# A change to a kernel

A Trainium2 kernel in Tile. Each change is traced through the code before it is run; then its result is given, and at the end why.

## The inputs

From the reference program:

~~~python
D_MODEL = 1024
BATCH = 1
SEQ = 256
DEPTH = 2
GRID_W = 64
CTX_LEN = 256
EPS = 1e-6
GLA_HEADS = 4
GLA_DK = 64
GLA_DV = 128
GLA_GATE_RANK = 16
GLA_GATE_NORM = 16.0
GLA_CHUNK = 64
MLA_HEADS = 4
MLA_NOPE = 128
MLA_ROPE = 64
MLA_V = 128
MLA_Q_RANK = 256
MLA_KV_RANK = 128
MLA_SCALE = (MLA_NOPE + MLA_ROPE) ** -0.5
ROPE_BASE = 10000.0
Q_BLOCK = 128
GLA_QK_W = GLA_HEADS * GLA_DK
GLA_V_W = GLA_HEADS * GLA_DV
MLA_V_W = MLA_HEADS * MLA_V
D_MIX = GLA_V_W + MLA_V_W
IN_PARTS = (('gla_q', GLA_QK_W), ('gla_k', GLA_QK_W), ('gla_v', GLA_V_W),
            ('gla_gf', GLA_GATE_RANK), ('gla_gb', GLA_GATE_RANK), ('gla_r', GLA_V_W),
            ('mla_cq', MLA_Q_RANK), ('mla_ckv', MLA_KV_RANK), ('mla_kr', MLA_ROPE))
D_IN = sum(w for _, w in IN_PARTS)
ALL_PARTS = tuple(n for n, _ in IN_PARTS)
CTX_STATE_PARTS = ('gla_k', 'gla_v', 'gla_gf', 'gla_gb', 'mla_ckv', 'mla_kr')
D_FF_DENSE = 2816
N_EXPERTS = 8
TOP_K = 2
D_FF_EXPERT = 3584
N_MOE = DEPTH // 2
def setup_inputs(seed: int = 0) -> dict:
    key = jax.random.key(seed)
    ks = iter(jax.random.split(key, 32))
    nrm = lambda shape, scale: jax.random.normal(next(ks), shape, jnp.float32) * scale
    gain = lambda shape: 1.0 + 0.02 * jax.random.normal(next(ks), shape, jnp.float32)
    D = D_MODEL
    return {
        'x': nrm((BATCH, SEQ, D), 1.0),
        'c': nrm((BATCH, D), 1.0),
        'ctx': nrm((BATCH, CTX_LEN, D), 1.0),
        'c_ctx': nrm((D,), 1.0),
        'w_mod': nrm((DEPTH, D, 6 * D), 0.5 * D ** -0.5),
        'b_mod': nrm((DEPTH, 6 * D), 0.02),
        'ln1_g': gain((DEPTH, D)),
        'ln2_g': gain((DEPTH, D)),
        'w_in': nrm((DEPTH, D, D_IN), D ** -0.5),
        'w_gla_g2': nrm((DEPTH, 2, GLA_GATE_RANK, GLA_QK_W), GLA_GATE_RANK ** -0.5),
        'b_gla_g2': nrm((DEPTH, 2, GLA_QK_W), 0.1),
        'gla_norm_g': gain((DEPTH, GLA_DV)),
        'mla_q_norm_g': gain((DEPTH, MLA_Q_RANK)),
        'w_uq': nrm((DEPTH, MLA_Q_RANK, MLA_HEADS * (MLA_NOPE + MLA_ROPE)), MLA_Q_RANK ** -0.5),
        'mla_kv_norm_g': gain((DEPTH, MLA_KV_RANK)),
        'w_ukv': nrm((DEPTH, MLA_KV_RANK, MLA_HEADS * (MLA_NOPE + MLA_V)), MLA_KV_RANK ** -0.5),
        'w_out': nrm((DEPTH, D_MIX, D), D_MIX ** -0.5),
        'ffn_w_gate': nrm((N_DENSE, D, D_FF_DENSE), D ** -0.5),
        'ffn_w_up': nrm((N_DENSE, D, D_FF_DENSE), D ** -0.5),
        'ffn_w_down': nrm((N_DENSE, D_FF_DENSE, D), D_FF_DENSE ** -0.5),
        'router_w': nrm((N_MOE, D, N_EXPERTS), D ** -0.5),
        'exp_w_gate': nrm((N_MOE, N_EXPERTS, D, D_FF_EXPERT), D ** -0.5),
        'exp_w_up': nrm((N_MOE, N_EXPERTS, D, D_FF_EXPERT), D ** -0.5),
        'exp_w_down': nrm((N_MOE, N_EXPERTS, D_FF_EXPERT, D), D_FF_EXPERT ** -0.5),
        'final_norm_g': gain((D,)),
    }
def setup_inputs(seed=0):
    import zlib
    import numpy as np
    out = dict(_drawn_inputs(seed))
    spreads = {}
    factors = {'ln1_g': 4.993,
     'ln2_g': 4.263,
     'b_gla_g2': 4.007,
     'gla_norm_g': 6.498,
     'mla_q_norm_g': 8.0,
     'mla_kv_norm_g': 8.0,
     'final_norm_g': 2.855}
    for name, (base, spread) in spreads.items():
        noise = np.random.default_rng([zlib.crc32(name.encode()), seed]).standard_normal(out[name].shape)
        drawn = base * np.exp(spread * noise) if base else spread * noise
        out[name] = jnp.asarray(drawn.astype(out[name].dtype))
    for name, factor in factors.items():
        out[name] = (out[name] * factor).astype(out[name].dtype)
    return out
~~~

## The kernel

This version passes the check below. Parts that the changes do not touch are left out, as marked.

~~~python
from contextlib import ExitStack
import numpy as np
import concourse.bass as bass
import concourse.tile as tile
from concourse import mybir
from concourse._compat import with_exitstack
F32 = mybir.dt.float32
F32R = mybir.dt.float32r
U8 = mybir.dt.uint8
U32 = mybir.dt.uint32
I32 = mybir.dt.int32
AF = mybir.ActivationFunctionType
ALU = mybir.AluOpType
AX = mybir.AxisListType
PSUM = bass.MemoryType.PSUM
P = 128
KD = 8
EPS = 1e-6
BS = [64, 32, 16, 8, 4, 2, 1]
NLEV = len(BS)
SCALE = 192.0 ** -0.5
FT0 = 22
PARTS = [(0, 8), (8, 8), (16, 6)]
NE = 8
NCH = 7
LOGEXP = "natural_log_exp_and_others"
(C_O32, C_ID, C_BC, C_ONE, C_S32, C_M256, C_M128, C_PERM, C_DUP, C_DUPS, C_COS, C_SIN, C_END) = (
    0, 32, 160, 672, 800, 832, 864, 896, 1024, 1152, 1280, 1536, 1792)
M_TRI, M_IOTA, M_FOLD, M_SLOT, M_TURN, M_END = 0, 128, 488, 496, 500, 508
NS, MORE = 96, 1
V_BM, V_LN1, V_LN2, V_FIN, V_GLA, V_QN, V_KVN, V_C, V_END = 0, 96, 112, 128, 136, 138, 142, 144, 160
G_TM, G_KM, G_MK, G_END = 0, 1920, 2176, 2560
Q_W, K_W, E_W = 64 * NLEV, 64 * (NLEV - 1), 960
@with_exitstack
def backbone(ctx: ExitStack, tc: tile.TileContext, io, out, dbg=None, upto="all"):
    nc = tc.nc
    dbg = dbg or {}
    def dump(name, ap):
        if name in dbg:
            nc.sync.dma_start(dbg[name], ap)
    def pool(stack, name, bufs=1, **kw):
        return stack.enter_context(tc.tile_pool(name=name, bufs=bufs, reuse_waits="tile", **kw))
# ... lines 43 to 47 left out
    def bank(name, tag="pj"):
        return ps.tile([P, 512], F32, tag=tag, name=name, bufs=2)
    def log_exp_set():
        tc.keep_in_program_order(nc.scalar.preload_act_table_set(LOGEXP))
    log_exp_set()
    vec = cst.tile([P, V_END], F32, name="vec")
    nc.sync.dma_start(vec, io["vecs"])
    cf = cst.tile([P, C_END], F32, name="cf")
    nc.sync.dma_start(cf[:, :C_ID], io["cst"][:, :C_ID])
    ident = cf[:, C_ID:C_ID + P]
    one = cst.tile([P, 1], F32, name="one")
    nc.vector.memset(one, 1.0)
    eps = cst.tile([P, 1], F32, name="eps")
    nc.vector.memset(eps, EPS)
    def x_tile(name):
        return xp.tile([P, KD, 512], F32, tag="x", name=name)
    modT = [cst.tile([P, 48, 2], F32, name=f"modT{i}") for i in range(2)]
    nc.gpsimd.memset(modT[1], 0.0)
    lnneg = cst.tile([P, 40], F32, name="lnneg")
    nc.vector.tensor_scalar(lnneg, vec[:, V_LN1:V_GLA], -0.5, None, op0=ALU.mult)
    gneg = cst.tile([P, 8], F32, name="gneg")
    nc.vector.tensor_scalar(gneg, vec[:, V_GLA:V_C], -0.5, None, op0=ALU.mult)
    cs = cst.tile([P, KD, 38], F32, name="cs")
    nc.gpsimd.memset(cs, 0.0)
    sg = cst.tile([P, 16], F32, name="sg")
    def log_sigmoid(o, x):
        nc.scalar.activation(o, x, AF.Abs)
        nc.scalar.activation(o, o, AF.Exp, scale=-1.0)
        nc.scalar.activation(o, o, AF.Ln, bias=one)
        nc.vector.scalar_tensor_tensor(o, x, 0.0, o, op0=ALU.min, op1=ALU.subtract)
# ... lines 78 to 81 left out
    def mm3(o, ah, al, bh, bl, first, last):
        nc.tensor.matmul(o, ah, bh, start=first, stop=False)
        nc.tensor.matmul(o, ah, bl, start=False, stop=False)
        pe_last[:] = [nc.tensor.matmul(o, al, bh, start=False, stop=last).ins]
    def split(src, hi, lo, eng=None):
        nc.scalar.activation(hi, src, AF.Copy)
        (eng or nc.vector).tensor_sub(lo, src, hi.bitcast(F32))
    def rstd_of(ms, n, tp, tag, preload=False):
        ln = tp.tile([P, n], F32, tag="n1", name=f"ln_{tag}", bufs=1)
# ... lines 91 to 95 left out
        y = tp.tile([P, n], F32, tag="n2", name=f"y_{tag}", bufs=1)
        moe_in["exp"] = nc.scalar.activation(y, ln, AF.Exp, scale=-0.5).ins
        a = tp.tile([P, n], F32, tag="n1", name=f"a_{tag}", bufs=1)
        nc.vector.scalar_tensor_tensor(a, ms, EPS, y, op0=ALU.add, op1=ALU.mult)
        nc.vector.tensor_mul(a, a, y)
        r = tp.tile([P, n], F32, tag="n3", name=f"r_{tag}", bufs=1)
        nc.vector.scalar_tensor_tensor(r, a, -3.0, y, op0=ALU.add, op1=ALU.mult)
        return r
    def token_sums(sq, nt, n, col, tag):
        q = n // 4
        st_ = bank(f"st_{tag}", "t0")[:, :q]
        for k in range(nt):
            s = sq(k)
            for j in range(4):
                nc.tensor.matmul(st_[32 * j:32 * j + 32], cf[:, col:col + 32], s[:, q * j:q * j + q],
                                 start=k == 0, stop=k == nt - 1)
        return st_
    def token_rs(st_, tp, tag, preload=False):
        q = st_.shape[1]
        rq = rstd_of(st_, q, tp, tag, preload)
        bc = bank(f"ms_{tag}", "t0")[:, :4 * q]
        for j in range(4):
            nc.tensor.matmul(bc[:, q * j:q * j + q], cf[:, C_BC + P * j:C_BC + P * j + P], rq, start=True, stop=True)
        return bc
    def x_sums(xT, tag, sq):
        def square(k):
            s = sq(k)
            if k % 2:
                nc.scalar.activation(s, xT[:, k], AF.Square)
            else:
                nc.vector.tensor_mul(s, xT[:, k], xT[:, k])
            return s
        return token_sums(square, KD, 512, C_O32, tag)
    def x_rs(st_, r, tp, tag, preload=False):
        nc.scalar.activation(r, token_rs(st_, tp, tag, preload), AF.Copy)
        return r
    def scales(layer, which, later=False):
        a = cst.tile([P, 8, 2], F32, tag="A", name=f"A{layer}{which}", bufs=2)
# ... lines 134 to 136 left out
        def fill_in(h):
            nc.vector.scalar_tensor_tensor(a[:, h], m[:, o + 8 + h.start:o + 8 + h.stop, :], 1.0,
                                           ln[:, h, None].to_broadcast([P, 4, 2]), op0=ALU.add, op1=ALU.mult)
# ... lines 140 to 144 left out
    def hl_tiles(name):
        hi = [hm.tile([P, 4, 512], F32R, tag="hi", name=f"{name}hi{i}", bufs=2) for i in range(2)]
        lo = [hm.tile([P, 4, 512], F32R, tag="lo", name=f"{name}lo{i}", bufs=2) for i in range(2)]
        def at(tiles):
            get = lambda k: tiles[k // 4][:, k % 4]
            get.whole = tiles
            return get
        return at(hi), at(lo)
    def modulated(xT, n, rs, a, b, hi, lo, tp, tag, ks=range(KD)):
        for k in ks:
            f = tp.tile([P, 512], F32, tag="f", name=f"f_{tag}{k}", bufs=5)
# ... lines 156 to 172 left out
    glc = pool(pre, "glc")
    stream = pool(pre, "stream")
    def raw_tile(shape, name):
        return stream.tile(shape, F32, tag="raw", name=name, bufs=2)
    def w_split(src, n, name, eng=None, shape=None):
        hi = stream.tile([P, KD, P], F32R, tag="whi", name=f"{name}h", bufs=2)[:, :n]
        lo = stream.tile([P, KD, P], F32R, tag="wlo", name=f"{name}l", bufs=2)[:, :n]
        if shape:
            hi, lo = (v.rearrange("p (j k) c -> p j k c", **shape) for v in (hi, lo))
        split(src, hi, lo, eng)
        return hi, lo
    def mod_turn(m, chunks):
        layer, c = chunks[0]
        pm = stream.tile([P, 512], F32, tag="pm", name=f"pm{layer}_{c}", bufs=1)
        nc.scalar.activation(pm, m, AF.Copy)
        for s in range(4):
            pe_last[:] = [nc.tensor.transpose(m[:, s * P:(s + 1) * P], pm[:, s * P:(s + 1) * P], ident).ins]
        n = 2 * len(chunks)
        red = stream.tile([P, 4, 8], F32, tag="red", name=f"red{layer}_{c}", bufs=1)[:, :, :n]
        nc.vector.tensor_reduce(red, m.rearrange("p (s j r) -> p s r j", s=4, j=4)[:, :, :n, :], axis=AX.X, op=ALU.add)
        for i, (layer, c) in enumerate(chunks):
# ... lines 194 to 196 left out
    def mod_group(chunks, src=None, tag="pj"):
        m = bank(f"mod{chunks[0][0]}_{chunks[0][1]}", tag)
        big = src is not None
        for i, (layer, c) in enumerate(chunks):
            at = 6 - 2 * i
            for h in range(2 if big else 4):
                n = 4 if big else 2
                raw = (src or stream).tile([P, n, 512], F32, tag="rm", name=f"rm{layer}_{c}_{h}", bufs=None if big else 2)
                w = io["w_mod"][layer, c]
                if big:
                    nc.sync.dma_start(raw.rearrange("p (h j) f -> p h j f", h=2),
# ... lines 208 to 210 left out
                for j in range(n):
                    k = n * h + j
                    g = k % 4
                    ins = nc.tensor.matmul(m[32 * g:32 * g + 32, :], cs[:, k, at:at + 32], raw[:, j, :],
                                           start=i == 0 and k < 4, stop=i == len(chunks) - 1 and k >= 4)
            pe_last[:] = [ins.ins]
            yield
        mod_turn(m, chunks)
        yield
    def mod_sums(groups, src, tp):
        for items in groups:
            sums = {}
            for layer, c in dict.fromkeys(i[:2] for i in items):
                vs = [v for l_, c_, v in items if (l_, c_) == (layer, c)]
                for h in range(2):
                    raw = src.tile([P, 4, 512], F32, tag="rm", name=f"rm{layer}_{c}_{h}", bufs=None)
                    nc.sync.dma_start(raw.rearrange("p (h j) f -> p h j f", h=2),
                                      io["w_mod"][layer, c, 2 * h:2 * h + 2].rearrange("h p j f -> p h j f"))
                    for j in range(4):
                        k = 4 * h + j
                        for v in vs:
                            by = cs[:, k, 6 + v:7 + v]
                            if k == 0:
                                sums[layer, c, v] = tp.tile([P, 512], F32, tag="msum", name=f"ms{layer}_{c}_{v}", bufs=4)
                            o = sums[layer, c, v]
                            if k == 0:
                                nc.vector.tensor_scalar(o, raw[:, j, :], by, None, op0=ALU.mult)
                            else:
                                nc.vector.scalar_tensor_tensor(o, raw[:, j, :], by, o, op0=ALU.mult, op1=ALU.add)
                        yield
            layer, c, _ = items[0]
            m = bank(f"mod{layer}_{c}")
            for g, i in enumerate(items):
                nc.tensor.matmul(m[32 * g:32 * g + 32, :], cf[:, C_ONE:C_ONE + 32], sums[i], start=True, stop=True)
            pm = stream.tile([P, 512], F32, tag="pm", name=f"pm{layer}_{c}", bufs=1)
            nc.scalar.activation(pm, m, AF.Copy)
            for s in range(4):
                nc.tensor.transpose(m[:, s * P:(s + 1) * P], pm[:, s * P:(s + 1) * P], ident)
            turned = m.rearrange("p (s g r) -> p g s r", s=4, g=4)
            for g, (layer, c, v) in enumerate(items):
                b = V_BM + 48 * layer + 4 * c
                nc.vector.tensor_add(modT[layer][:, 4 * c:4 * c + 4, v], turned[:, g, :, 0], vec[:, b:b + 4])
            yield
    def mod_chunks(layer, groups, src=None):
        for g in groups:
            yield from mod_group([(layer, c) for c in g], src)
    def drain(steps):
        for _ in steps:
            pass
    xT = x_tile("x0")
    for h in range(2):
        nc.sync.dma_start(xT[:, 4 * h:4 * h + 4], io["xT"][:, 4 * h:4 * h + 4])
    nc.sync.dma_start(cf[:, C_ID:C_ONE], io["cst"][:, C_ID:C_ONE])
    rs0 = glc.tile([P, 512], F32, tag="tmr", name="rs0", bufs=1)
    boot = ExitStack()
    start = boot.enter_context(tc.tile_pool(name="start", bufs=6, side=SIDE_R, reuse_waits="tile"))
    x_rs(x_sums(xT, "l0", lambda k: start.tile([P, 512], F32, tag="sq", name=f"sq0{k}", bufs=2)), rs0, start, "l0")
    drain(mod_group([(0, 0), (0, 2)], start, "t2"))
    w_first = []
    def load_first(i):
        w_first.append(raw_tile([P, 2, KD, P], f"rw0_{2 * i}"))
        nc.sync.dma_start(w_first[i], io["w_in"][0, i].rearrange("p (j k c) -> p j k c", j=2, c=P))
    load_first(0)
    tmr = glc.tile([P, 2, E_W], F32R, tag="tmr", name="tmr", bufs=1)
    kmr = glc.tile([P, 2, P], F32R, name="kmr")
    mask = glc.tile([P, 6, 64], U8, name="mask")
    def gla_constants(tp):
        raw = tp.tile([P, G_KM], F32, tag="gcr", name="gcr", bufs=1)
        nc.sync.dma_start(raw, io["gcst"][:, G_TM:G_KM])
        nc.gpsimd.tensor_copy(tmr.rearrange("p a b -> p (a b)"), raw)
        raw = tp.tile([P, G_KM], F32, tag="gcr", name="gcr2", bufs=1)[:, :G_END - G_KM]
        nc.sync.dma_start(raw, io["gcst"][:, G_KM:])
        nc.gpsimd.tensor_copy(kmr.rearrange("p a b -> p (a b)"), raw[:, :G_MK - G_KM])
        nc.gpsimd.tensor_copy(mask.rearrange("p a b -> p (a b)"), raw[:, G_MK - G_KM:])
    def layer_mix(layer, xT, x_src, fill, end, begun=None):
        ctx_on = layer == 0
        NQ = 512 if ctx_on else 256
        with ExitStack() as ll:
# ... lines 289 to 291 left out
            w2 = act.tile([P, 512], F32, tag="w2", name="w2", bufs=1)
            nc.sync.dma_start(w2[64:97], io["w2"][:, layer])
            kc = act.tile([P, 512], F32, tag="kc", name="kc", bufs=1)
            cq = act.tile([P, 2, 512], F32, name="cq")
            ckv = act.tile([P, 512], F32, name="ckv")
# ... lines 297 to 299 left out
            def proj_first():
                oo = [bank(f"pj0_{t}", ("pj", "t1")[t // 2]) for t in range(4)]
                def cut(p_, i):
                    hi, lo = w_split(w_first[p_][:, :, 4 * i:4 * i + 4], KD, f"w0_{p_}{i}", shape=dict(j=2))
                    return [(hi[:, j], lo[:, j]) for j in range(2)]
                def part(w, ts_, i, js):
                    for j in js:
                        k = 4 * i + j
                        for t in ts_:
                            hi, lo = w[t % 2 if len(w) == 2 else t]
                            mm3(oo[t], hi[:, j, :], lo[:, j, :], hhi(k), hlo(k), k == 0, k == KD - 1)
                def ordered(f, *args):
                    with tc.issue_after(pe_last[0]):
                        f(*args)
# ... lines 314 to 331 left out
                def rest():
                    part(w, range(4), 1, range(4))
                    yield from oo
# ... lines 335 to 384 left out
            o = next(first) if first else proj(0, 512)
            nc.scalar.activation(kc[0:96, :], o[0:96, :], AF.Copy)
            for t in range(1, 5):
                which = (t - 1) // 2
                n = 512 if which == 0 else NQ
                o = next(first) if first and t < 4 else proj(t, n)
                sc = 0.125 if which else 1.0
                if t % 2:
                    nc.scalar.activation(kq[:, which, 0, :n], o, AF.Copy, scale=sc)
                else:
                    nc.vector.tensor_scalar(kq[:, which, 1, :n], o, sc, None, op0=ALU.mult)
            if layer == 0:
                nc.sync.dma_start(cf[:, C_ONE:], io["cst"][:, C_ONE:])
                with tc.tile_pool(name="gcr", bufs=1, reuse_waits="tile") as gcr:
                    gla_constants(gcr)
# ... lines 400 to 405 left out
            with ExitStack() as gl:
                g1p = pool(gl, f"gla{layer}")
                *gates, cross = gla_states(layer, g1p, tmp, kq, vt, kc, w2)
                go = g1p.tile([P, 4, NQ], F32, name=f"go{layer}")
                def latents(i):
                    o = proj(9 + i if i else 5, NQ if i else 512)
                    if i:
                        nc.scalar.activation(cq[:, i - 1, :NQ], o, AF.Copy)
                    else:
                        nc.scalar.activation(ckv, o, AF.Copy)
                        norm_kv()
                    if i == 2:
                        norm_q()
                def sq_of(src, n, tag):
                    s = tmp.tile([P, n], F32, tag="sq", name=f"sq_{tag}", bufs=2)
                    nc.scalar.activation(s, src, AF.Square)
                    return s
                def norm_kv():
                    st_ = token_sums(lambda k: sq_of(ckv, 512, f"ck{layer}"), 1, 512, C_M128, f"ck{layer}")
                    r = token_rs(st_, tmp, f"ck{layer}")
                    nc.vector.scalar_tensor_tensor(ckv, ckv, gneg[:, 6 + layer:7 + layer], r, op0=ALU.mult, op1=ALU.mult)
                def norm_q():
                    st_ = token_sums(lambda k: sq_of(cq[:, k, :NQ], NQ, f"cq{layer}{k}"), 2, NQ, C_M256, f"cq{layer}")
                    r = token_rs(st_, tmp, f"cq{layer}")
                    for k in range(2):
                        g = gneg[:, 2 + 2 * layer + k:3 + 2 * layer + k]
                        nc.vector.scalar_tensor_tensor(cq[:, k, :NQ], cq[:, k, :NQ], g, r, op0=ALU.mult, op1=ALU.mult)
                def out_gate(h):
                    o = proj(12 + h, NQ)
                    s = tmp.tile([P, NQ], F32, tag="f", name=f"sr{layer}_{h}", bufs=2)
                    log_sigmoid(s, o)
                    nc.scalar.activation(s, s, AF.Exp)
                    nc.vector.tensor_mul(go[:, h, :], o, s)
                work = [lambda i=i: latents(i) for i in range(3)] + [lambda h=h: out_gate(h) for h in range(4)]
                ts_ = (2, 3, 0, 1) if ctx_on else (0, 1)
                late, prep = [], None
                for n, t in enumerate(ts_):
                    late.append(gla_tile(layer, t, g1p, tmp, kq, vt, *gates, cross))
                    for w in (work[4 * n:4 * n + 4] if ctx_on else work[7 * n:7 * n + 7]):
                        w()
                        next(fill, None)
                        next(fill, None)
                    if n == 1:
                        mhi, mlo = hl_tiles(f"m{layer}")
                    if n == len(ts_) - 2:
                        prep = mla_queries(layer, NQ, g1p, tmp, act, kc, cq)
                    while n and late:
                        late.pop(0)(go, mhi, mlo)
                drain(fill)
                xT = x_tile(f"xr{layer}")
                nc.sync.dma_start(xT[:, :, :NQ], x_src)
# ... lines 457 to 463 left out
            for t in range(KD):
                w_t = io["w_out"][layer, t // 2]
                if t < 2:
                    raw = stream.tile([P, 1, KD, P], F32, tag="rm", name=f"ro{layer}_{t}", bufs=2)
                    nc.sync.dma_start(raw, w_t[:, t:t + 1])
                elif t % 2 == 0:
# ... lines 470 to 473 left out
                    elif t == 4:
                        raw = glc.tile([P, 2, KD, P], F32, tag="tmr", name=f"ro{layer}_{t}", bufs=1)
# ... lines 476 to 494 left out
    def mla_queries(layer, NQ, m1, tmp, act, kc, cq):
        wuq = raw_tile([P, 2, 768], f"wuq{layer}")
        nc.sync.dma_start(wuq, io["w_uq"][layer])
        wukv = raw_tile([P, 2, 4, P], f"wukv{layer}")
        nc.sync.dma_start(wukv, io["w_ukv"][layer])
        cosT, sinT = cf[:, C_COS:C_COS + 256], cf[:, C_SIN:C_SIN + 256]
        def rope(dst, sw, tag):
            t = tmp.tile([P, 512], F32, tag="f", name=f"rp{layer}{tag}", bufs=2)[:, :256]
            nc.vector.tensor_mul(t, sw, sinT)
            nc.vector.tensor_mul(dst, dst, cosT)
            nc.vector.tensor_add(dst, dst, t)
        def whole(name):
            return tmp.tile([P, 512], F32, tag="f", name=f"{name}{layer}", bufs=2)
# ... lines 508 to 528 left out
        def queries(h):
            qn = m1.tile([P, 512], F32, tag="eq", name=f"qn{h}", bufs=2)[:, :NQ]
            o = bank(f"qn{layer}_{h}")[:, :NQ]
            for k in range(2):
                nc.tensor.matmul(o, wuq[:, k, 128 * h:128 * h + 128], cq[:, k, :NQ], start=k == 0, stop=k == 1)
            nc.scalar.activation(qn, o, AF.Copy)
            qa = m1.tile([P, 2, 512], F32R, tag="kz", name=f"qa{h}", bufs=2)[:, :, :NQ]
            o = bank(f"qa{layer}_{h}")[:, :NQ]
            nc.tensor.matmul(o, wukv[:, 0, h], qn, start=True, stop=True)
            split(o, qa[:, 0], qa[:, 1])
            return qa[:, 0], qa[:, 1]
        return kr, qr, queries, wukv
    def hi_lo(tp, hi_tag, lo_tag, n, name, lo_tp=None):
        return tuple(p_.tile([P, 512], F32R, tag=g, name=f"{name}_{g}", bufs=1)[:, :n]
                     for p_, g in ((tp, hi_tag), (lo_tp or tp, lo_tag)))
    def mla(layer, NQ, m1, tmp, ckv, mhi, mlo, kr, qr, queries, wukv):
# ... lines 545 to 554 left out
        for h in range(4):
# ... lines 556 to 559 left out
            u = tmp.tile([P, 512], F32, tag="sq", name=f"u{layer}_{h}", bufs=2)[:, :NQ]
            for grp in range(2 if ctx_on else 1):
                k0 = 0 if grp == 0 else 2
                nk = 4 - k0
                pth = m1.tile([P, 4, 256], F32R, tag="ek", name=f"pth{layer}_{h}{grp}", bufs=2)
                ptl = m1.tile([P, 4, 256], F32R, tag="qz", name=f"ptl{layer}_{h}{grp}", bufs=2)
                for qi in range(2):
# ... lines 567 to 572 left out
                    mx = tmp.tile([P, 4], F32, tag="mx", name=f"mx{layer}_{h}{q}", bufs=3)
                    nc.vector.reduce_max(mx[:, 0:1], s, axis=AX.X)
                    nc.vector.tensor_scalar(mx[:, 1:2], mx[:, 0:1], -SCALE, None, op0=ALU.mult)
                    pr = tmp.tile([P, 512], F32, tag="f", name=f"pr{layer}_{h}{q}", bufs=2)[:, :nk * P]
# ... lines 577 to 592 left out
    def gla_states(layer, g1, tmp, kq, vt, kc, w2):
        ctx_on = layer == 0
        ghi, glo = {}, {}
        for t in (2, 3, 0, 1):
            ghi[t] = g1.tile([P, 512], F32R, tag=f"gh{t}", name=f"ghi{t}", bufs=1)
            glo[t] = g1.tile([P, 512], F32R, tag=f"gl{t}", name=f"glo{t}", bufs=1)
        pst = g1.tile([P, 4, 2, 2, P], F32, name="pst")
        dps = bank(f"dps{layer}", "t2")
        for t in (2, 3, 0, 1):
# ... lines 602 to 604 left out
            a = tmp.tile([P, 512], F32, tag="sq", name=f"ga{layer}_{t}", bufs=2)
# ... lines 606 to 614 left out
            kt = tmp.tile([P, 512], F32, tag="f", name=f"kt{layer}_{t}", bufs=2)
# ... lines 616 to 630 left out
        dsum = tmp.tile([P, 512], F32, tag="sq", name=f"ds{layer}", bufs=2)
# ... lines 632 to 635 left out
        dec = g1.tile([P, 4, 4], F32, name="dec")
        nc.scalar.activation(dec, dtr.rearrange("p (c t r) -> p c t r", c=4, t=4)[:, :, :, 0], AF.Exp)
        S = {(3, 0): pst[:, 2, :, 0], (2, 1): pst[:, 3, :, 1]}
        for d, t, frm in ((0, 0, 3), (1, 1, 2), (0, 1, 0), (1, 0, 1)):
            src = S[frm, d]
            S[t, d] = dst = g1.tile([P, 2, P], F32, name=f"S{t}{d}")
# ... lines 642 to 644 left out
        cross = [g1.tile([P, P], F32, name=f"cross{hh}") for hh in range(2)]
# ... lines 646 to 648 left out
    def gla_tile(layer, t, g1, tmp, kq, vt, S, ghi, glo, cross):
        ts_ = slice(t * P, t * P + P)
        o = bank(f"o{layer}_{t}", "t2")
        ss = g1.tile([P, 4], F32, tag="ss", name=f"ss{layer}_{t}", bufs=2)
        for p_ in range(2):
            tag = f"{layer}_{t}{p_}"
            q, k = kq[:, 1, p_, ts_], kq[:, 0, p_, ts_]
            eq = g1.tile([P, 2, Q_W], F32, tag="eq", name=f"eq{tag}", bufs=2)
            ek = g1.tile([P, 2, 512], F32, tag="ek", name=f"ek{tag}", bufs=2)
            qz = g1.tile([P, 8, P], F32, tag="qz", name=f"qz{tag}", bufs=2)
            kz = g1.tile([P, 8, P], F32, tag="kz", name=f"kz{tag}", bufs=2)
# ... lines 660 to 676 left out
            for hh in range(2):
# ... lines 678 to 686 left out
                at = g1.tile([P, 64], F32, tag="at", name=f"at{tag}{hh}", bufs=4)
# ... lines 688 to 701 left out
                junk = tmp.tile([P, P], F32, tag="jk", name=f"jk{tag}{hh}", bufs=1)
                nc.scalar.activation(junk, oo, AF.Square, scale=128.0 ** -0.5, accum_out=ss[:, h:h + 1])
        rs = rstd_of(ss, 4, g1, f"o{layer}_{t}")
        on = tmp.tile([P, 512], F32, tag="sq", name=f"on{layer}_{t}", bufs=2)
        nc.vector.tensor_mul(on.rearrange("p (h v) -> p h v", h=4), o.rearrange("p (h v) -> p h v", h=4),
                             rs[:, :, None].to_broadcast([P, 4, P]))
        def done(go, mhi, mlo):
            tr = bank(f"tr{layer}_{t}", "t2")
            for h in range(4):
                nc.tensor.transpose(tr[:, h * P:h * P + P], on[:, h * P:h * P + P], ident)
            g = go[:, :, ts_]
            nc.vector.scalar_tensor_tensor(g, tr.rearrange("p (h t) -> p h t", h=4), gneg[:, layer:layer + 1], g,
                                           op0=ALU.mult, op1=ALU.mult)
            split(g, mhi.whole[0][:, :, ts_], mlo.whole[0][:, :, ts_], nc.gpsimd)
        return done
    def ffn(xT):
        with ExitStack() as ll:
            fm = ll.enter_context(tc.tile_pool(name="fm", bufs=4, reuse_waits="tile"))
            a2, sh2, g2 = scales(0, 1)
            hhi, hlo = hl_tiles("f")
            with ExitStack() as nl:
                md = pool(nl, "mdf", side=SIDE_R)
                st_ = x_sums(xT, "f", lambda k: md.tile([P, 512], F32, tag="sq", name=f"sqf{k}", bufs=8))
                rs = x_rs(st_, md.tile([P, 512], F32, name="rsf"), md, "f")
# ... lines 726 to 730 left out
            def step(n):
                for _ in range(n):
                    next(steps, None)
            for k0, nk in PARTS:
                ghi = fp.tile([P, KD, 512], F32R, tag="ghi", name=f"ghi{k0}")
                glo = fp.tile([P, KD, 512], F32R, tag="glo", name=f"glo{k0}")
                for t in range(nk):
# ... lines 738 to 747 left out
                    s = tmp.tile([P, 512], F32, tag="f", name=f"sg{k0 + t}", bufs=2)
# ... lines 749 to 764 left out
            sq = [hm.tile([P, 4, 512], F32, tag="lo", name=f"sq1{i}", bufs=2) for i in range(2)]
            log_exp_set()
            rs = x_rs(x_sums(xT, "l1", lambda k: sq[k // 4][:, k % 4]), glc.tile([P, 512], F32, name="rs1"), tmp, "l1")
# ... lines 768 to 770 left out
    def open_moe():
# ... lines 772 to 774 left out
        mraw.extend((raws.enter_context(tc.tile_pool(name="mraw", bufs=8, side=SIDE_R, reuse_waits="tile")), raws))
        x = tok.tile([P, 2, 1024], F32, name="xtok")
        mc = tok.tile([P, M_END], F32, name="mc")
        nc.sync.dma_start(mc, io["mcst"])
        wr = tok.tile([P, KD, 32], F32, name="wr")
        nc.sync.dma_start(wr, io["w_r"])
        wsh = tok.tile([P, KD, NE], F32, name="wsh")
        nc.vector.tensor_mul(wsh, wr[:, :, :NE], sh2[:, :, 0:1].to_broadcast([P, KD, NE]))
        csum = tok.tile([P, NE], F32, name="csum")
# ... lines 784 to 787 left out
        lconst = tok.tile([P, NE], F32, name="lconst")
        nc.vector.tensor_copy(lconst, lc[:, :NE])
        lg = bank("lg", "t2")
        ss = tok.tile([P, 2, 5], F32, name="ss")
        moe_in.update(x=x, mc=mc, lg=lg, lconst=lconst, ss=ss, a2=a2, sh2=sh2, g2=g2)
        tb = {}
        def squares(part, src):
            junk = bank(f"junk{part}", "t2").rearrange("p (t c) -> p t c", t=2)
            for t in range(2):
                nc.scalar.activation(junk[:, t, :src.shape[2]], src[:, t], AF.Square, scale=1.0 / 32,
                                     accum_out=ss[:, t, part:part + 1])
# ... lines 799 to 818 left out
    def moe(xT):
        mr = mraw[0]
        with ExitStack() as ll:
# ... lines 822 to 825 left out
            def token_rstd(i, s, tag, **kw):
                ms = tmp.tile([P, 2], F32, tag="ms", name=f"ms_{tag}", bufs=2)[:, :i]
                nc.vector.tensor_reduce(ms, s, axis=AX.X, op=ALU.add)
                return rstd_of(ms, i, tmp, tag, **kw)
            rs = token_rstd(2, ss, "m")
            rooted = moe_in["exp"]
            lgq = mp.tile([P, 256], F32, name="lgq")
# ... lines 833 to 836 left out
            g2row, g2rest = (mp.tile([P, 512 // (1 + i)], F32, name=f"g2row{i}") for i in range(2))
# ... lines 838 to 846 left out
            lgs = mp.tile([P, 2, 8], F32, name="lgs")
# ... lines 848 to 851 left out
            tx = xp.tile([P, 2, 2, 1024], F32R, tag="x", name="tx")
# ... lines 853 to 855 left out
            mx = mp.tile([P, 2, 8], F32, name="mx")
            ix = mp.tile([P, 2, 8], U32, name="ix")
# ... lines 858 to 860 left out
            fx = mp.tile([P, 2, 2], F32, name="fx")
            nc.vector.tensor_copy(fx, ix[:, :, 0:2])
            oh = mp.tile([P, 2, 2, 8], F32, name="oh")
            nc.vector.tensor_tensor(oh, mc[:, None, None, M_IOTA:M_IOTA + 8].to_broadcast([P, 2, 2, 8]),
                                    fx[:, :, :, None].to_broadcast([P, 2, 2, 8]), op=ALU.is_equal)
            msel = mp.tile([P, 2, 8], F32, name="msel")
# ... lines 867 to 874 left out
            pos = mp.tile([P, 2, 8], F32, name="pos")
# ... lines 876 to 879 left out
            key = mp.tile([P, NE], F32, name="key")
            tally = mp.tile([P, NE], F32, name="tally")
            nc.vector.tensor_copy(tally, count)
            nc.vector.scalar_tensor_tensor(key, count, float(NE), names, op0=ALU.mult, op1=ALU.subtract)
            grid = mp.tile([P, 3, NE, NE], F32, name="grid")
# ... lines 885 to 887 left out
            rank = mp.tile([P, NE], F32, name="rank")
# ... lines 889 to 891 left out
            def in_turn(name, src, dt=F32):
                nc.vector.tensor_tensor(part, turn_of, src[:, None, :].to_broadcast([P, NE, NE]), op=ALU.mult)
                o = mp.tile([P, NE], F32, name=f"{name}f")
                nc.vector.tensor_reduce(o, part, axis=AX.X, op=ALU.add)
                if dt != F32:
                    i = mp.tile([P, NE], dt, name=name)
                    nc.vector.tensor_copy(i, o)
                    return i
                return o
# ... lines 901 to 916 left out
            def load(src, name, home=None):
                if home is None:
                    home = free[rot[0] % len(free)]
                    rot[0] += 1
                tp, tag, bufs = home
                raw = tp.tile([P, 2048], F32, tag=tag, name=name, bufs=bufs)
                n, e, at = src
                nc.sync.dma_start(raw, io[n][bass.ds(which[e], 1), at].rearrange("o p c -> p (o c)"))
                return raw
            def zeroed(shape, name, tp, dt=F32, **kw):
                z = tp.tile(shape, dt, name=name, **kw)
                (nc.vector if tp is ps else nc.gpsimd).memset(z.bitcast(F32), 0.0)
                return z
            G, U = (bank(n) for n in "GU")
            T, Tt = (bank(n, "t0") for n in ("T", "Tt"))
            Y, Y3 = (bank(n, "t1") for n in ("Y", "Y3"))
            back = zp.tile([P, 4, 256], F32R, name="back")
            yf = zeroed([P, 2, 512], "yf", zp)
            yhi, ylo = (zp.tile([P, 2, 512], F32R, name=n) for n in ("yhi", "ylo"))
            def select(e):
                sel = xsp.tile([P, 2, 2, NS], F32R, tag="sel", name=f"sel{e}", bufs=2)
                for i in range(2):
                    for t in range(2):
                        nc.vector.tensor_scalar(sel[:, t, i, :], iota, at_turn[t][:, e + i:e + i + 1], None, op0=ALU.is_equal)
                return sel
            def gather_pair(e, xs):
                sel = select(e)
                for k in range(KD):
                    o = bank(f"gx{e}_{k}", "t2")[:, :2 * NS]
                    for i, src in enumerate((thi, tlo)):
                        for t in range(2):
                            nc.tensor.matmul(o, src[:, t, k * P:k * P + P], sel[:, t].rearrange("p i s -> p (i s)"),
                                             start=i + t == 0, stop=i + t == 2)
                    nc.scalar.activation(xs[:, k].rearrange("p i s -> p (i s)"), o, AF.Identity, bias=sh2[:, k, 0:1],
                                         scale=a2[:, k, 0:1])
            def tokens_of(e):
                return xsp.tile([P, KD, 2, NS], F32, tag="xs", name=f"xs{e}", bufs=2)
            wts = mp.tile([P, 4, 2], F32, name="wts")
            comb = mp.tile([P, 2, 8], F32, name="comb")
            def weigh():
                nc.vector.tensor_sub(wts[:, 0], mx[:, :, 1], mx[:, :, 0])
                nc.scalar.activation(wts[:, 0], wts[:, 0], AF.Exp)
                nc.vector.tensor_scalar(wts[:, 1], wts[:, 0], 1.0, None, op0=ALU.add)
                nc.vector.reciprocal(wts[:, 2], wts[:, 1])
                nc.vector.tensor_mul(wts[:, 3], wts[:, 0], wts[:, 2])
                for t in range(2):
                    nc.vector.tensor_scalar(comb[:, t, :], oh[:, t, 0, :], wts[:, 2, t:t + 1], None, op0=ALU.mult)
                    nc.vector.scalar_tensor_tensor(comb[:, t, :], oh[:, t, 1, :], wts[:, 3, t:t + 1], comb[:, t, :],
                                                   op0=ALU.mult, op1=ALU.add)
            def weights_of(e, at, homes=(None, None)):
                return [load((n, e, at), f"{n}{e}_{at}", h) for n, h in zip(("w_eg", "w_eu"), homes)]
# ... lines 968 to 971 left out
            cmax = mp.tile([P, 1], F32, name="cmax")
            counts = in_turn("counts", tally)
            nc.vector.reduce_max(cmax, counts, axis=AX.X)
            cint = mp.tile([P, 1], I32, name="cint")
            nc.vector.tensor_copy(cint, cmax)
            over = mp.tile([P, NE], F32, name="over")
            nc.vector.tensor_scalar(over, counts, 64.5, None, op0=ALU.is_gt)
            oint = mp.tile([P, NE], I32, name="oint")
# ... lines 980 to 983 left out
            where = zp.tile([P, NE, 256], F32, name="where")
            def lay_out():
                for e in range(0, NE, 2):
                    o = bank(f"where{e}", "t2")
                    for i in range(4):
                        col = at_turn[i % 2][:, e + i // 2:e + i // 2 + 1]
                        nc.tensor.matmul(o[:, i * P:i * P + P], col.to_broadcast([P, P]), ident, start=True, stop=True)
                    nc.scalar.activation(where[:, e:e + 2].rearrange("p e t -> p (e t)"), o, AF.Copy)
            def send_back(e):
                for q in range(4):
                    nc.vector.tensor_scalar(back[:, q], where[:, e], mc[:, M_SLOT + q:M_SLOT + q + 1], None,
                                            op0=ALU.is_equal)
            def outcome(big):
                for dh in range(2):
                    rows, rest = slice(64 * dh, 64 * dh + 64), slice(64 - 64 * dh, 128 - 64 * dh)
                    nc.vector.tensor_mul(yf[rows, dh], Y[rows], g2row[rows])
                    if big:
                        for v in range(2):
                            r = slice(rest.start + 32 * v, rest.start + 32 * v + 32)
                            nc.vector.tensor_mul(yf[r, dh, 256 * v:256 * v + 256], Y3[r, :256], g2rest[r])
                    else:
                        nc.gpsimd.memset(yf[rest, dh], 0.0)
                split(yf, yhi, ylo)
            def scatter(e):
                for dh in range(2):
                    for t in range(2):
                        o = bank(f"sc{e}_{dh}{t}", "t2")
                        for q in range(2):
                            w = slice(256 * q, 256 * q + 256)
                            for n, v in enumerate((yhi, ylo)):
                                nc.tensor.matmul(o[:, w], back[:, 2 * dh + q, t * P:t * P + P], v[:, dh, w],
                                                 start=n == 0, stop=n == 1)
                        w = slice(512 * dh, 512 * dh + 512)
                        nc.vector.scalar_tensor_tensor(x[:, t, w], o, comb_turn[t][:, e:e + 1], x[:, t, w],
                                                       op0=ALU.mult, op1=ALU.add)
            def width(p):
                return 512 if p < 3 else 256
# ... lines 1021 to 1039 left out
            def gated(e, p, big):
                N = width(p)
                s = mp.tile([P, 512], F32, tag="s", name=f"s{e}{p}{big}", bufs=2)[:, :N]
                tc.keep_in_program_order(nc.scalar.activation(s, G[:, :N], AF.Silu))
                nc.vector.tensor_mul(s, U[:, :N], s)
                s3 = None
                if big:
                    s3 = mp.tile([P, 512], F32, tag="s3", name=f"s3{e}{p}", bufs=2)[:, :N]
                    nc.scalar.activation(s3, T[:, :N], AF.Copy)
                return s, s3
            def turn(e, p, hid, big):
                N = width(p)
# ... lines 1052 to 1055 left out
                ht = mp.tile([P, 512], F32, tag="ht", name=f"ht{e}{p}{big}", bufs=2)[:, :N]
                nc.scalar.activation(ht, tr, AF.Copy)
                h3 = None
                if big:
# ... lines 1060 to 1062 left out
                    h3 = mp.tile([P, 4, 2, 32], F32, tag="h3", name=f"h3{e}{p}", bufs=2)[:, :N // P]
                    sg3 = mp.tile([P, 4, 2, 32], F32, tag="sg3", name=f"sg3{e}{p}", bufs=1)[:, :N // P]
# ... lines 1065 to 1110 left out
            def soon(e):
                return tc.switch_hint({mybir.EngineType.PE: large[e]}, 2, f"size{e}")
            def run_main():
# ... lines 1114 to 1116 left out
                for e in range(1, NE):
                    xs = nxt or xs
                    raws = weights_of(e, 0, homes[:2])
                    first, done = gate_up(e, 0, xs, 0, raws, True, False, 64)
# ... lines 1121 to 1124 left out
                    nxt = tokens_of(e + 1) if e % 2 and e + 1 < NE else None
                    at = rot[0] % len(free)
                    for arm in tc.Switch(large[e], 2, hint):
                        rot[0] = at
# ... lines 1129 to 1134 left out
            lnrow = hm.tile([P, 1024], F32, tag="hi", name="lnrow", bufs=2)
            nc.sync.dma_start(lnrow, io["ln_row"])
            many = nc.values_load(cint[0:1, 0:1], min_val=0, max_val=256)
            for lo_, hi_ in ((NS, NS + P), (NS + P, 256)):
                with tc.If(many > lo_):
                    overflow(tc, nc, lo_, dict(locals(), ps_bank=bank, mm3=mm3, split=split, io=io))
                    log_exp_set()
            fs = mp.tile([P, 2, 2], F32, name="fs")
            for n in range(2):
                for t in range(2):
                    junk = mp.tile([P, 512], F32, tag="sg", name=f"junk{n}{t}", bufs=2)
                    nc.scalar.activation(junk, x[:, t, 512 * n:512 * n + 512], AF.Square, scale=1.0 / 32,
                                         accum_out=fs[:, t, n:n + 1])
            res = hm.tile([P, 2, 1024], F32, tag="lo", name="res", bufs=2)
# ... lines 1149 to 1151 left out
            for t in range(2):
                for n in range(2):
                    v = res[:, t, 512 * n:512 * n + 512]
                    if n:
                        nc.scalar.activation(v, v, AF.Copy, scale=rs[:, t:t + 1])
                    else:
                        nc.vector.tensor_scalar(v, v, rs[:, t:t + 1], None, op0=ALU.mult)
                nc.sync.dma_start(out[:, t], res[:, t])
    xT = layer_mix(0, xT, io["xT"], mod_chunks(0, ((4, 5), (6, 7), (8, 9))), lambda: None)
# ... lines 1161 to 1168 left out
    spill = dram.tile([P, KD, 256], F32, name="spill")
    nc.sync.dma_start(spill, xT[:, :, :256])
    xT = layer_mix(1, xT, spill, iter(()), open_moe, begun)
    if xT is None:
        pre.close()
# ... lines 1174 to 1177 left out
def overflow(tc, nc, first, v):
    mc, pos, comb, x, thi, tlo, io, mr = (v[n] for n in ("mc", "pos", "comb", "x", "thi", "tlo", "io", "mr"))
    a2, sh2, g2, ident, ones, bank, mm3, split = (
        v[n] for n in ("a2", "sh2", "g2", "ident", "ones", "ps_bank", "mm3", "split"))
    one_up = M_IOTA + 1 + first
    with tc.tile_pool(name=f"ov{first}", bufs=1, reuse_waits="tile") as op, tc.For_i(0, NE, 1) as ev:
        pc = op.tile([P, 4], F32, name="pc")
# ... lines 1185 to 1187 left out
        sel = op.tile([P, 2, P], F32R, name="ovsel")
        sel_t = op.tile([P, 256], F32R, name="ovselT")
        w_slot = op.tile([P, 1], F32, name="ovw")
        o = bank("s2t", "t2")
        for t in range(2):
            nc.vector.tensor_scalar(sel[:, t, :], mc[:, one_up:one_up + P], pc[:, t:t + 1], None, op0=ALU.is_equal)
            nc.tensor.transpose(o[:, t * P:t * P + P], sel[:, t, :].bitcast(F32), ident)
        for t in range(2):
            nc.tensor.matmul(o[:, 256:257], sel[:, t, :].bitcast(F32), pc[:, 2 + t:3 + t], start=t == 0, stop=t == 1)
        nc.scalar.activation(sel_t, o[:, :256], AF.Copy)
        nc.vector.tensor_copy(w_slot, o[:, 256:257])
        xhi = op.tile([P, KD, P], F32R, name="ovxhi")
        xlo = op.tile([P, KD, P], F32R, name="ovxlo")
        for k in range(KD):
# ... lines 1202 to 1205 left out
            f = op.tile([P, 512], F32, tag="sg", name=f"ovgf{k}", bufs=2)[:, :P]
# ... lines 1207 to 1209 left out
        def cut(src, name):
            hi = op.tile([P, 1024], F32R, tag="ehi", name=f"{name}h", bufs=2)
            lo = op.tile([P, 1024], F32R, tag="elo", name=f"{name}l", bufs=2)
            split(src, *(w.rearrange("p (k c) -> p k c", c=src.shape[2]) for w in (hi, lo)))
            return hi, lo
        def weights(n, at, width=None):
            src = io[n][bass.ds(ev, 1), at].rearrange("o p c -> p (o c)")
            if width is None:
                return src
            return src.rearrange("p (k h f) -> p k h f", k=2, h=2)[:, :, width]
        y = [bank(f"ovy{n}") for n in range(2)]
        for c in range(NCH):
            oo = []
            for i, n in enumerate(("w_eg", "w_eu")):
                o = bank(f"oveg{c}{i}", f"t{i}")
                for half in range(2):
                    raw = op.tile([P, 4, 512], F32, tag="raw", name=f"ovr{c}{i}{half}", bufs=3)
# ... lines 1227 to 1238 left out
            s = op.tile([P, 512], F32, tag="sg", name=f"ovs{c}", bufs=2)
# ... lines 1240 to 1244 left out
            hh = op.tile([P, 512], F32R, tag="hh", name=f"ovhh{c}", bufs=2)
            hl = op.tile([P, 512], F32R, tag="hl", name=f"ovhl{c}", bufs=2)
            split(tr, hh, hl)
            for half in range(2):
                raw = op.tile([P, 2, 1024], F32, tag="raw", name=f"ovd{c}{half}", bufs=3)
# ... lines 1250 to 1257 left out
        g2row = op.tile([P, 2, 512], F32, name="ovg2")
        for n in range(2):
            o = bank(f"ovg{n}", "t2")
            for q in range(4):
                dg = op.tile([P, P], F32, tag="dg", name=f"ovdg{n}{q}", bufs=2)
# ... lines 1263 to 1265 left out
        for n in range(2):
            f = op.tile([P, 512], F32, tag="sg", name=f"ovyf{n}", bufs=2)
            nc.vector.scalar_tensor_tensor(f, y[n], w_slot, g2row[:, n], op0=ALU.mult, op1=ALU.mult)
            yh = op.tile([P, 512], F32R, tag="hh", name=f"ovyh{n}", bufs=2)
            yl = op.tile([P, 512], F32R, tag="hl", name=f"ovyl{n}", bufs=2)
# ... lines 1271 to 1277 left out
SIDE_R = "right"
def constants():
# ... lines 1280 to 1325 left out
    return {"cst": c, "mcst": np.ascontiguousarray(m.astype(f)), "gcst": np.ascontiguousarray(g.astype(f))}
def layout(x, c, ctx, c_ctx, w_mod, b_mod, ln1_g, ln2_g, w_in, w_gla_g2, b_gla_g2, gla_norm_g,
           mla_q_norm_g, w_uq, mla_kv_norm_g, w_ukv, w_out, ffn_w_gate, ffn_w_up, ffn_w_down,
           router_w, exp_w_gate, exp_w_up, exp_w_down, final_norm_g):
# ... lines 1330 to 1332 left out
    rows = [b_mod.reshape(96, P), ln1_g.reshape(16, P), ln2_g.reshape(16, P), final_norm_g.reshape(8, P),
            gla_norm_g.reshape(2, P), mla_q_norm_g.reshape(4, P), mla_kv_norm_g.reshape(2, P),
            c.reshape(8, P), c_ctx.reshape(8, P)]
# ... lines 1336 to 1369 left out
def build(arrays, dbg_shapes=None, upto="all"):
    import concourse.bacc as _bacc
    nc = _bacc.Bacc("TRN2", target_bir_lowering=False, num_devices=1)
    io = {n: nc.dram_tensor(f"in_{n}", v.shape, mybir.dt.from_np(v.dtype), kind="ExternalInput").ap()
          for n, v in arrays.items()}
    out = nc.dram_tensor("out_0", (P, 2, 1024), F32, kind="ExternalOutput").ap()
    dbg = {n: nc.dram_tensor(f"dbg_{n}", s, F32, kind="ExternalOutput").ap() for n, s in (dbg_shapes or {}).items()}
    with tile.TileContext(nc) as tc:
        backbone(tc, io, out, dbg, upto)
    return nc
def kernel(**inputs):
    from concourse.bass_utils import run_bass_kernel_spmd as _run
    arrays = layout(**{k: np.asarray(v) for k, v in inputs.items()})
    nc = build(arrays)
    r = _run(nc, [{f"in_{n}": v for n, v in arrays.items()}], core_ids=[0])
    o = r.results[0]["out_0"]
    return np.ascontiguousarray(o.transpose(1, 0, 2).reshape(1, 256, 1024))
~~~

## The check

Each version is built for the chip and then run in the instruction-level simulator with its race detector on. The run must end, and the outputs must be finite and agree with the reference within bounds. A version can fail by a data race, a semaphore race, a deadlock, NaN or inf, wrong values, a read of memory that it has not written, or a refusal by the build. The simulator fills memory that was never written with NaN and refuses most reads of bytes that still belong to an earlier tile. Tile gives a tile its slot at its first write; tiles of one tag take their slots in the order in which the code first writes them, while other ready work may be reordered; a deadlock over slots is found when the kernel is built.

## Change 1, to the kernel above

~~~diff
--- before.py
+++ after.py
@@ -222,16 +222,20 @@
             sums = {}
             for layer, c in dict.fromkeys(i[:2] for i in items):
                 vs = [v for l_, c_, v in items if (l_, c_) == (layer, c)]
-                for h in range(2):
-                    raw = src.tile([P, 4, 512], F32, tag="rm", name=f"rm{layer}_{c}_{h}", bufs=None)
-                    nc.sync.dma_start(raw.rearrange("p (h j) f -> p h j f", h=2),
-                                      io["w_mod"][layer, c, 2 * h:2 * h + 2].rearrange("h p j f -> p h j f"))
-                    for j in range(4):
-                        k = 4 * h + j
+                for h in range(2 if src else 4):
+                    n = 4 if src else 2
+                    raw = (src or stream).tile([P, n, 512], F32, tag="rm", name=f"rm{layer}_{c}_{h}", bufs=None if src else 2)
+                    if src:
+                        nc.sync.dma_start(raw.rearrange("p (h j) f -> p h j f", h=2),
+                                          io["w_mod"][layer, c, 2 * h:2 * h + 2].rearrange("h p j f -> p h j f"))
+                    else:
+                        nc.sync.dma_start(raw, io["w_mod"][layer, c, h])
+                    for j in range(n):
+                        k = n * h + j
                         for v in vs:
                             by = cs[:, k, 6 + v:7 + v]
                             if k == 0:
-                                sums[layer, c, v] = tp.tile([P, 512], F32, tag="msum", name=f"ms{layer}_{c}_{v}", bufs=4)
+                                sums[layer, c, v] = tp.tile([P, 512], F32, tag="msum", name=f"ms{layer}_{c}_{v}", bufs=len(items))
                             o = sums[layer, c, v]
                             if k == 0:
                                 nc.vector.tensor_scalar(o, raw[:, j, :], by, None, op0=ALU.mult)
@@ -443,8 +447,8 @@
                     late.append(gla_tile(layer, t, g1p, tmp, kq, vt, *gates, cross))
                     for w in (work[4 * n:4 * n + 4] if ctx_on else work[7 * n:7 * n + 7]):
                         w()
-                        next(fill, None)
-                        next(fill, None)
+                        for _ in range(8):
+                            next(fill, None)
                     if n == 1:
                         mhi, mlo = hl_tiles(f"m{layer}")
                     if n == len(ts_) - 2:
@@ -1157,7 +1161,8 @@
                     else:
                         nc.vector.tensor_scalar(v, v, rs[:, t:t + 1], None, op0=ALU.mult)
                 nc.sync.dma_start(out[:, t], res[:, t])
-    xT = layer_mix(0, xT, io["xT"], mod_chunks(0, ((4, 5), (6, 7), (8, 9))), lambda: None)
+    fill = mod_sums([[(0, c, v) for v in range(2)] for c in range(4, 10)], None, stream)
+    xT = layer_mix(0, xT, io["xT"], fill, lambda: None)
     if xT is None:
         pre.close()
         return
~~~

### Trace

1. The hunks, in order.
 - Hunk 1a (`mod_sums`): with `src` None, `raw` comes from `stream`, tag "rm", shape [P,2,512], bufs=2, four loads `io["w_mod"][layer, c, h]`, `k = n*h + j`.
 - Hunk 1b: tag "msum" gets `bufs=len(items)` instead of 4.
 - Hunk 2 (`layer_mix`): `fill` advances 8 steps per work item instead of 2.
 - Hunk 3: layer 0's `fill` becomes `mod_sums` over six groups `[(0,c,0),(0,c,1)]`, c = 4..9, with `src=None`, `tp=stream`. It touches `stream` tags "rm", "msum", "pm", PSUM tag "pj", `cs`, `cf[:, C_ONE:C_ONE+32]`, `ident`, `vec`, `modT[0]`.

2. Load indices. Does the small path address `w_mod` correctly? The big form reads `[layer, c, 2h:2h+2]` as "h p j f", with tile index (h j), j=2. So `w_mod[layer, c]` is [4, P, 2, 512] and k = 2·h + j. The new path: h=0 gives k=0,1; h=1 gives k=2,3; h=3 gives k=6,7. `[layer, c, h]` is [P,2,512], the shape of `raw`; both sides are F32, so a plain SP DMA needs no cast. Shapes and k agree.

3. `if src` and `src or stream`. With None both choose the small path. For another caller with a pool as `src`, `if src` takes the big path with n=4 and `bufs=None`, the old code. Those calls are left out.

4. "rm" slots. `bufs=2` and 4 KiB per partition match `mod_group`'s small form and `ro{layer}_{t}` ([P,1,8,128] = 4 KiB). Load h=2 needs slot 0 back from h=0. Its readers are four vector instructions (k=0,1 × v=0,1), traced before load h=1. They need only `cs`, the load and the "msum" slots. No reader of an old "rm" tile is traced after the tile that replaces it, so this rotation closes.

5. "msum" slots. `len(items)` = 2, and each group creates `sums[0,c,0]` and `sums[0,c,1]`: two live tiles, two slots. Group c=5 first writes at k=0 and needs the slots of c=4, whose last readers are the two `matmul(..., sums[i], start=True, stop=True)`. These are traced before c=5's first step. Both tiles are fully written by `tensor_scalar` at k == 0 before `scalar_tensor_tensor` reads `o`. Is there a bufs clash on one tag? The other `mod_sums` call is left out, with its `tp` and group length; hunk 1b gives it exactly as many slots as items, at most the old 4.

6. Scalar column. `by = cs[:, k, 6+v:7+v]`. The writers of `cs` (lines 78 to 81) are left out, apart from `memset(cs, 0.0)`. The old `mod_group` used `cs[:, k, at:at+32]` with at = 6 for chunk 0 and 4 for chunk 1, putting columns 6,7 at rows 0,1 and 2,3; `mod_turn` keeps n = 2·len(chunks) rows. So columns 6 and 7 are the two vectors, v=0 and v=1. The bytes are written, and an fp32 SBUF pointer scalar is legal on VectorE.

7. Step count. A group yields once per j: 8 yields, then one after the turn, 9 in all; six groups give 54. With ctx_on, n=0 runs work[0:4], n=1 runs work[4:7]: 7 items × 8 = 56 ≥ 54. The turns fall at steps 9, 18, 27, 36, 45, 54, that is after work items 2, 3, 4, 5, 6, 7. Steps 55 and 56 return None and `drain(fill)` finds nothing. In layer 1 `fill` is `iter(())`, so hunk 2 does nothing there.

8. PSUM tag "pj". `m = bank(f"mod{layer}_{c}")` takes a "pj" slot of two. Can a live bank be overtaken? `m` is allocated, written, copied, transposed and read within one step, with no yield between. The `proj` outputs in `latents` and `out_gate` are consumed inside `w()` before the fill steps; `gla_tile`'s long-lived `o` is on "t2". The old fill held `m` across work items, so the new one holds it more briefly. No slot cycle shows.

9. Ones operand. `cf[:, C_ONE:C_ONE+32]` is columns 672..703. Its writer is `dma_start(cf[:, C_ONE:], ...)` under `if layer == 0`, traced before the `gl` block where `fill` first runs. Tile orders the matmul after it. Written in time.

10. What the matmuls write into `m`. `for g, i in enumerate(items): matmul(m[32*g:32*g+32, :], ...)`. With two items g=0 writes partitions 0..31 and g=1 writes 32..63. Each has `start=True` in its own quadrant, so neither clears the other's bits; the Trainium skill, "PSUM — Partial Sum Buffer", says groups in different quadrants of a bank are independent, and that the first flag clears bits, not data. Partitions 64..127 of the new tile receive no write. In the old `mod_group`, `g = k % 4` covered all four quadrants; the old `mod_sums` was sized for four items (bufs=4, `g=4` in `turned`).

11. The next read. `nc.scalar.activation(pm, m, AF.Copy)` reads the whole [128, 512] tile. Who has written `m[64:128]` under the name `mod0_4`? Nobody. The slot is one of two "pj" banks, used earlier by `pj0_0`, `pj0_1` and `proj` outputs; at step 9 it last held an earlier "pj" tile. These bytes still belong to that earlier tile, and the simulator refuses such a read. No line between the matmuls and the copy fills them: the full-bank transposes into `m` come after the copy and depend on `pm`. This holds on every schedule, at the first group, c=4.

12. Would the values matter? The transposes move `pm` partitions 64..127 to columns 64..127 of each 128-block, which are g=2,3 in `turned`. The `tensor_add` reads only `turned[:, g, :, 0]` for g=0,1. Stale finite data would not reach `modT`, so the arithmetic is sound; the fault is the read itself.

13. Destination. `modT[0][:, 4c:4c+4, v]` for c=4..9 covers rows 16..39, both v, with bias `vec[:, 16:20]` up to `vec[:, 36:40]`. The same chunks 4..9 as before. One PSUM input per `tensor_add`, which is legal.

14. Space. `stream` gains tag "msum": 2 × 2048 = 4096 bytes per partition, unless the left-out call already places it there. The pool lives through both layers. The total cannot be formed from the printed lines; the kernel reuses tags heavily, so a refusal for space is possible but not shown.

15. Weighing. Indices, slots and step counts close in steps 2 to 9. A build refusal over 4 KiB or over the "msum" tag would come first but rests on unseen lines. The read in step 11 of `m[64:128]`, never written by this tile, is certain once the run reaches the first turn. The forecast is a refused read of PSUM bytes still belonging to an earlier "pj" tile.

Verdict before the run: it reads memory that it has not written, or goes out of bounds (chance of passing: 9 in 100).

### Result

The version read memory that it had not written, or went out of bounds.

~~~text
RuntimeError: Attempt to read data for psum tensor mod0_4_1104 (id: 49) accessed memory that's potentially conflicting with
  - pj0_5_998 (line 49, id: 45)
~~~

## Trying a fix

Step 11 found it. The message's `mod0_4_1104` (id 49) is that bank at the first turn; `pj0_5_998` (id 45, line 49) is the earlier "pj" tile. A repair must fill all four quadrants before the copy; repeating items in the loop also covers shorter groups.

~~~diff
--- before.py
+++ after.py
@@ -245,6 +245,6 @@
             layer, c, _ = items[0]
             m = bank(f"mod{layer}_{c}")
-            for g, i in enumerate(items):
-                nc.tensor.matmul(m[32 * g:32 * g + 32, :], cf[:, C_ONE:C_ONE + 32], sums[i], start=True, stop=True)
+            for g in range(4):
+                nc.tensor.matmul(m[32 * g:32 * g + 32, :], cf[:, C_ONE:C_ONE + 32], sums[items[g % len(items)]], start=True, stop=True)
             pm = stream.tile([P, 512], F32, tag="pm", name=f"pm{layer}_{c}", bufs=1)
             nc.scalar.activation(pm, m, AF.Copy)
~~~

Four matmuls now write `m[0:128]` whole, so the copy and the transposes touch only bytes of this tile; g = 2, 3 hold repeats that `turned` never reads. A group of four keeps its old form. The two "msum" slots gain readers but no tile, and the build already fitted. What remains is a fault that the refused read hid, such as wrong values from left-out lines; none shows in the printed ones. Chance of passing: 88 in 100.

The patched version passed the check.

The run confirms that writing all four quadrants of `m` cures the refused read, and that no second fault stood behind it in the simulator; it was not run on a chip. The whole change stays. The price is two repeated matmuls in each group of two, 12 over the six groups. The view `turned` spans their results too; it is the `tensor_add` that never reads them, so the repair changes no value that reaches `modT` and only makes the copy read written bytes. Filling all four quadrants was not the only possible repair: narrowing the copy and the transposes to the partitions written would also keep them off the old bytes. No other printed place needs mending.

## Why change 1 failed

The simulator's rule that bytes still belonging to an earlier tile may not be read decides the case; groups of four items, in a caller left out, likely protected these lines before. Likely only the checker objects (not run on a chip): the Trainium skill, "PSUM — Partial Sum Buffer", says unwritten bytes keep old, readable data, and here the add skips the columns that they reach.

The trace in hindsight. Steps 10 and 11 decided the case, and they hold. Step 11 left the earlier owner unnamed; the message names it.

The runs settle the doubts of steps 5, 14 and 15: the build accepted the "msum" tag and its slots, and the patched version keeps both. Step 6 inferred the `cs` columns without their writers; the agreeing outputs bear it out.

Step 5's view of the other `mod_sums` call rested on a caller that is left out, as did step 3.

To carry over. When a change makes code write less of a tile, as a helper here that fills one quadrant per item and now gets fewer items, compare the bytes written with those of every later read of that tile, including reads whose extra rows are discarded.
